# A change to a kernel

A Trainium2 kernel in raw Bass. Each change is traced through the code before it is run; then its result is given, and at the end why.

## The inputs

From the reference program:

~~~python
D_MODEL = 1024
BATCH = 1
SEQ = 512
DEPTH = 2
PLE_DIM = 256
D_FF = 2816
HEAD_DIM = 64
QBLK = 128
NUM_BUCKETS = 32
MAX_DISTANCE = 128
NEG = -1e30
FORCE = 1e6
EPS = 1e-6
NSA_HEADS = 6
NSA_KV_HEADS = 2
NSA_GROUP = NSA_HEADS // NSA_KV_HEADS
CMP_BLOCK = 32
CMP_STRIDE = 16
CMP_HIDDEN = 256
SLC_BLOCK = 64
N_SELECT = 16
WINDOW = 512
DIFF_HEADS = 4
DIFF_QK_DIM = HEAD_DIM // 2
HGRN_HEADS = 6
HGRN_KEY_DIM = 64
HGRN_VAL_DIM = 64
HGRN_CHUNK = 64
NSA_WIDTH = NSA_HEADS * HEAD_DIM
KV_WIDTH = NSA_KV_HEADS * HEAD_DIM
DIFF_WIDTH = DIFF_HEADS * HEAD_DIM
HGRN_WIDTH = HGRN_HEADS * HGRN_VAL_DIM
HGRN_KEY_WIDTH = HGRN_HEADS * HGRN_KEY_DIM
MIX_WIDTH = NSA_WIDTH + DIFF_WIDTH + HGRN_WIDTH
N_BIAS_HEADS = NSA_HEADS + DIFF_HEADS
IN_SIZES = (NSA_WIDTH, KV_WIDTH, KV_WIDTH, KV_WIDTH, KV_WIDTH, KV_WIDTH, KV_WIDTH, NSA_HEADS * 3,
            DIFF_WIDTH, DIFF_WIDTH, DIFF_WIDTH,
            HGRN_KEY_WIDTH, HGRN_KEY_WIDTH, HGRN_WIDTH, HGRN_WIDTH)
~~~

The reference program's inputs, by name, type and shape:

~~~text
x: float32 [1, 512, 1024]
p: float32 [2, 1, 512, 256]
rel_bias: float32 [32, 10]
hgrn_lb_logits: float32 [2, 384]
ffn1_norm: float32 [2, 1024]
ffn1_w_gate: float32 [2, 1024, 2816]
ffn1_w_up: float32 [2, 1024, 2816]
ffn1_w_down: float32 [2, 2816, 1024]
mix_norm: float32 [2, 1024]
w_in: float32 [2, 1024, 3474]
w_out: float32 [2, 1024, 1024]
nsa_q_norm: float32 [2, 64]
nsa_k_norm: float32 [2, 3, 64]
nsa_cmp_pos: float32 [2, 2, 32, 64]
nsa_cmp_w1: float32 [2, 2, 2048, 256]
nsa_cmp_w2: float32 [2, 2, 256, 64]
diff_q_norm: float32 [2, 32]
diff_k_norm: float32 [2, 32]
diff_lambda: float32 [2, 4, 32]
diff_subln: float32 [2, 64]
hgrn_out_norm: float32 [2, 64]
ffn2_norm: float32 [2, 1024]
ffn2_w_gate: float32 [2, 1024, 2816]
ffn2_w_up: float32 [2, 1024, 2816]
ffn2_w_down: float32 [2, 2816, 1024]
ple_norm: float32 [2, 1024]
ple_w_gate: float32 [2, 1024, 1024]
ple_w_proj: float32 [2, 256, 1024]
ple_post_norm: float32 [2, 1024]
~~~

## The kernel

This version passes the check below. Parts that the changes do not touch are left out, as marked.

~~~python
import math
from contextlib import ExitStack
import numpy as np
import concourse.bass as bass
from concourse import mybir
from concourse.alu_op_type import AluOpType as ALU
ACT = mybir.ActivationFunctionType
AX = mybir.AxisListType
F32 = mybir.dt.float32
F32R = mybir.dt.float32r
U32 = mybir.dt.uint32
P = 128
D_MODEL, SEQ, DEPTH, PLE_DIM, D_FF = 1024, 512, 2, 256, 2816
HEAD = 64
# ... lines 15 to 18 left out
CMP_BLOCK, CMP_STRIDE, CMP_HIDDEN = 32, 16, 256
NCMP = SEQ // CMP_STRIDE - 1
CPAD = 32
PAIRS = CMP_BLOCK // 2
DIFF_HEADS, DIFF_QK = 4, 32
HGRN_HEADS = 6
KT = D_MODEL // P
FT = D_FF // P
QT = SEQ // P
THIRDS = ((0, 8), (8, 15), (15, 22))
BIAS_HEADS = NSA_HEADS + DIFF_HEADS
LINE = P + SEQ
WIDE = KT * P
SLOTS = 3
AHEAD = 2
LEVELS = 9
# ... lines 35 to 46 left out
for _name, _n in (("ident", 128), ("ones", 128), ("sum64", 128), ("sum32", 128), ("half", 2), ("quarter", 4),
# ... lines 48 to 50 left out
NCONST = _at
_at = 0
SMALL = {}
for _name, _n in (("gq", 1), ("gdq", 1), ("gsub", 1), ("nlam", 1), ("lam2", 64), ("e", 8),
                  ("max", 3), ("tot", 3), ("rec", 3), ("lb", 6), ("lc", 6), ("li", 6), ("ab", 6), ("rt", 4),
                  ("nm", 16), ("sum", 16), ("coef", 16), ("t01", 3), ("cmax", 24), ("csum", 24), ("ccoef", 24)):
    SMALL[_name] = (_at, _n)
    _at += _n
NSMALL = _at
TILES = ["ck", "cv", "hf0", "hf1", "hf2", "hq0", "hq1", "hq2", "sk", "wk", "nq0", "nq1", "nq2", "dk0", "dk1", "dq0",
# ... lines 61 to 70 stand in the diff
CMP_PART_AT = {0: 2, 1: 3, 2: 3, 3: 4, 4: 5, 5: 6, 6: 7, 7: 8}
def chunk_order():
    order = []
# ... lines 74 to 82 stand in the diff
            order += [(name + "_gate", ft), (name + "_up", ft)]
        for dt in range(KT):
            order += [(name + "_down", dt, third) for third in range(3)]
    order += [("ple_proj", h) for h in range(2)]
    order += [("ple_gate", dt) for dt in range(KT)]
    return order
CHUNKS = chunk_order()
CHUNK = {key: n for n, key in enumerate(CHUNKS)}
NCHUNKS = len(CHUNKS)
EVERY = [(layer, key) for layer in range(DEPTH) for key in CHUNKS]
def chunk_width(key):
    if key[0].startswith("nat"):
        return 2 * NAT[key[0][3]]
# ... lines 96 to 104 left out
class Counts:
    def __init__(self, nc, ctx, known):
        self.nc, self.ctx, self.known, self.layer = nc, ctx, known, 0
        self.sems, self.n, self.seen, self.bank, self.frees, self.slot = {}, {}, {}, {}, {}, {}
        for kind in known.get("kinds", ()):
# ... lines 110 to 114 left out
    def tick(self, kind, *key, frees=None, layer=None):
        key = (self.layer if layer is None else layer, *key)
        self.n[kind] = self.n.get(kind, 0) + 1
        assert (kind, *key) not in self.seen, (kind, *key)
        self.seen[(kind, *key)] = self.n[kind]
        if frees is not None:
            content = (self.layer, frees)
            assert content not in self.frees, content
            self.frees[content] = (kind, *key)
        return self.sem(kind), 1
    def done(self, kind, *key, layer=None):
        if not self.known:
            return self.sem(kind), 1
        return self.sem(kind), self.known["seen"][(kind, self.layer if layer is None else layer, *key)]
# ... lines 129 to 133 left out
    def facts(self):
        return {"kinds": sorted(k for k in self.sems if k != "any"), "seen": self.seen, "frees": self.frees,
                "bank": self.bank, "slot": self.slot}
def layers(nc, a, known):
    nc.disable_value_cache = True
    ctx = ExitStack()
    with ctx:
# ... lines 141 to 150 left out
        xh, xl = sb("xh", [P, KT, SEQ], F32R), sb("xl", [P, KT, SEQ], F32R)
# ... lines 152 to 170 left out
        gates = sb("gates", [P, QT, 18])
# ... lines 172 to 177 left out
        vv = sb("vv", [P, QT, 4, P])
# ... lines 179 to 202 left out
        hv = sb("hv", [P, QT, 3, P])
# ... lines 204 to 231 left out
        def sm(name, k=0, n=1):
            at = SMALL[name][0] + k
            return small[:, at:at + n]
# ... lines 235 to 248 left out
        tick, done, freed = counts.tick, counts.done, counts.freed
        def bank_of(content):
            if not known:
                return main[0]
            which, n = known["bank"][(counts.layer, content)]
            return (main, side)[which][n % 4]
# ... lines 255 to 263 left out
        with nc.Block() as block:
# ... lines 265 to 326 left out
            def _(pe):
                turn, held = {0: 0, 1: 0}, {}
                def take(content, which=1, at=None):
                    if at is None:
                        at = turn[which] % 4
                        turn[which] += 1
                    if (which, at) in held:
                        layer, old = held[which, at]
                        pe.wait_ge(*freed(old, layer=layer))
                    held[which, at] = (counts.layer, content)
                    counts.bank[(counts.layer, content)] = (which, at)
                    return (main, side)[which][at]
                def three(out, lh, ll, rh, rl, start, stop, **kw):
                    nc.tensor.matmul(out, lh, rh, start=start, stop=False, **kw)
                    nc.tensor.matmul(out, lh, rl, start=False, stop=False, **kw)
                    return nc.tensor.matmul(out, ll, rh, start=False, stop=stop, **kw)
                def chunk(key):
                    c, n = counts.layer * NCHUNKS + CHUNK[key], chunk_width(key)
                    pe.wait_ge(*done("weights_lo", c, layer="all"))
                    return wh[:, c % SLOTS, 0:n], wl[:, c % SLOTS, 0:n]
                def from_x(key, stage=None, at=None):
                    out = take(key, 0, at)
                    h, l = chunk(key)
                    for k in range(KT):
                        if stage:
                            pe.wait_ge(*done("x_lo", stage, k))
                        ks = slice(k * P, (k + 1) * P)
                        mm = three(out[:], h[:, ks], l[:, ks], xh[:, k, :], xl[:, k, :], k == 0, k == KT - 1)
                    mm.then_inc(*tick("product", key))
# ... lines 356 to 361 left out
                def head_squares(name, blocks, n=SEQ):
                    out = take(("head_squares", name))
                    pe.wait_ge(*done("head_sq", name))
                    nc.tensor.matmul(out[:, 0:n], const_(blocks), zs[:, slot_of(name) % 2, 0:n], start=True,
                                     stop=True).then_inc(*tick("head_squares", name))
                def ffn(name):
# ... lines 368 to 372 left out
                    for dt in range(KT):
                        out = take((name + "_down", dt), 0)
                        for third, (lo, hi) in enumerate(THIRDS):
                            key = (name + "_down", dt, third)
                            h, l = chunk(key)
                            for f in range(lo, hi):
# ... lines 379 to 381 left out
                                mm = three(out[:], h[:, fs], l[:, fs], ffh[:, f, :], ffl[:, f, :], f == 0,
                                           f == FT - 1)
                            if third < 2:
                                mm.then_inc(*tick("product", key))
                        mm.then_inc(*tick("product", key))
                nat_outs = {}
                def project(group, step):
                    names = GROUP_OF[group]
                    if step < len(names):
# ... lines 391 to 394 left out
                        if name == TILES[1]:
                            out = take("turned")
                            pe.wait_ge(*done("factor", "mix"))
                            for t in range(QT):
                                ts = slice(t * P, (t + 1) * P)
                                mm = nc.tensor.transpose(out[:, ts], rb[:, ts], const_("ident"))
                            mm.then_inc(*tick("turned"))
                    elif group in NAT:
# ... lines 403 to 406 left out
                        for t in range(QT):
                            ts = slice(t * P, (t + 1) * P)
                            for kk in range(2):
                                k, ks = 2 * c + kk, slice(kk * w, (kk + 1) * w)
                                mm = three(nat_outs[group][t][:, 0:w], xh[:, k, ts], xl[:, k, ts], h[:, ks],
                                           l[:, ks], k == 0, k == KT - 1)
                        mm.then_inc(*tick("product", ("nat" + group, c)))
                    if 0 < step <= len(names) and names[step - 1] in NORMED:
                        name = names[step - 1]
                        head_squares(name, "sum32" if name[0] == "d" else "sum64")
                def level(p, lev):
                    g = p * LEVELS + lev
# ... lines 419 to 423 left out
                    outs = [take(("h", p, lev, hh)) for hh in range(2)]
                    if lev < 7:
                        parts = [(t * P, t * P, t * P, P) for t in range(QT)]
                    elif lev == 7:
                        parts = [(t * P, 2 * t * P, (2 * t + 1) * P, P) for t in range(2)]
                    else:
                        parts = [(2 * t * P, t * P, 2 * P, 2 * P) for t in range(2)]
                    for n, (o, s, t, w) in enumerate(parts):
                        for hh in range(2):
                            rows = slice(64 * hh, 64 * hh + 64)
                            first = hf[rows, p, :] if lev < 0 else zv[rows, g % 2, :]
                            second = hq[rows, p, :] if lev < 0 else zv[rows, g % 2, :]
                            mm = nc.tensor.matmul(outs[hh][:, o:o + w], first[:, s:s + P], second[:, t:t + w],
                                                  start=True, stop=True)
                            if n == len(parts) - 1:
                                mm.then_inc(*(tick("hgrn_scores", g, hh) if lev >= 0 else tick("hgrn_same", p, hh)))
                def hgrn_values(p):
                    out = take(("hgrn", p), 0)
                    pe.wait_ge(*freed(("h", p, 6, 1)))
                    pe.wait_ge(*freed(("h", p, 8, 1)))
                    for j in range(QT):
                        for hh in range(2):
                            rows = slice(HEAD * hh, HEAD * hh + HEAD)
                            mm = nc.tensor.matmul(out[rows, j * P:(j + 1) * P], hv[:, j, p, rows],
                                                  sdiag[:, hh, j * P:(j + 1) * P], start=(j == 0),
                                                  stop=False, skip_group_check=True)
                        for hh in range(2):
                            if j < QT - 1:
                                rows = slice(HEAD * hh, HEAD * hh + HEAD)
                                o = (0, 3, 5)[j] * P
                                mm = nc.tensor.matmul(out[rows, (j + 1) * P:SEQ], hv[:, j, p, rows],
# ... lines 455 to 473 stand in the diff
                    kv = k // 4
                    if k % 4 == 0:
                        hidden[kv] = take(("hidden", kv))
                        pe.wait_ge(*done("windows", kv))
                    pe.wait_ge(w1_in[k % W1_SLOTS], 16 * (counts.layer * W1_LOADS[k % W1_SLOTS] + k // W1_SLOTS + 1))
                    for m in range(4 * (k % 4), 4 * (k % 4) + 4):
                        mm = nc.tensor.matmul(hidden[kv][0:n2, 0:CMP_HIDDEN], w2c[:, m, :],
                                              w1[:, k % W1_SLOTS, m % 4, :],
                                              start=(m == 0), stop=(m == PAIRS - 1))
                    mm.then_inc(*tick("cmp_part", k))
                def cmp_turn(kv):
                    out = take(("hiddenT", kv))
                    pe.wait_ge(*done("cmp_gelu", kv))
                    for k in range(2):
                        mm = nc.tensor.transpose(out[:, k * n2:(k + 1) * n2], hid[0:n2, k * P:(k + 1) * P],
                                                 const_("ident")[0:n2, 0:n2])
                    mm.then_inc(*tick("cmp_turned", kv))
                def cmp_make(kv):
                    out = take(("compressed", kv))
                    pe.wait_ge(*freed(("hiddenT", kv)))
                    pe.wait_ge(*done("w2_padded", kv))
                    for g in range(2):
                        for k in range(2):
                            pad = w2p[:, kv, k, 1 - g:3 - g, :].rearrange("p a d -> p (a d)")
                            part = hidT[:, k, g * NCMP:(g + 1) * NCMP]
                            if kv == 0:
                                mm = nc.tensor.matmul(out[:, CPAD * g:CPAD * g + NCMP], pad, part,
                                                      start=(k == 0), stop=(k == 1))
                            else:
                                mm = nc.tensor.matmul(out[CPAD * g:CPAD * g + NCMP, 0:P], part, pad,
                                                      start=(k == 0), stop=(k == 1))
                    mm.then_inc(*tick("cmp_made", kv))
                def group_c():
                    for step in range(STEPS["C"]):
                        project("C", step)
# ... lines 509 to 521 left out
                def compressed_scores():
                    pe.wait_ge(*done("kc"))
                    pe.wait_ge(*done("normed", "nq2", 0))
                    for part, rs in enumerate(((0, 1), (2,))):
                        out = take(("cmp_scores", part))
                        for n, (r, i) in enumerate((r, i) for r in rs for i in range(QT)):
                            mm = nc.tensor.matmul(out[:, n * 2 * CPAD:(n + 1) * 2 * CPAD],
                                                  q[:, r, i * P:(i + 1) * P], kc[:], start=True, stop=True)
                        mm.then_inc(*tick("cmp_scores", part))
                def turn_compressed():
                    pe.wait_ge(*done("cmp_probs"))
                    for r in range(3):
                        out = take(("cmp_turn", r))
                        for i in range(QT):
                            mm = nc.tensor.transpose(out[0:2 * CPAD, i * P:(i + 1) * P], cp[:, r * QT + i, :],
                                                     const_("ident"))
                        mm.then_inc(*tick("cmp_probsT", r))
                def nsa():
                    outs = {}
                    for u in range(8):
# ... lines 542 to 556 left out
                        if u >= 2:
                            r, b = (u - 2) // 2, u % 2
                            for j in range(QT):
                                for g in range(NSA_KV):
                                    rows = slice(HEAD * g, HEAD * g + HEAD)
                                    pe.wait_ge(*freed(("t", u - 2, g, j)))
                                    mm = nc.tensor.matmul(outs[r][rows, j * P:SEQ], vv[:, j, b, rows],
                                                          probsT[g][:, col0(j):col0(j + 1)], start=False,
                                                          stop=False, skip_group_check=True)
                            mm.then_inc(*tick("values_used", u - 2))
# ... lines 567 to 570 left out
                        if 1 <= u <= 6:
                            for j in range(QT):
                                for g in range(NSA_KV):
                                    out = take(("t", u - 1, g, j))
                                    pe.wait_ge(*done("probs_scaled", u - 1, g, QT - 1))
                                    for i in range(j, QT):
                                        at = row0(i) + j * P
                                        mm = nc.tensor.transpose(out[:, i * P:(i + 1) * P],
                                                                 probs[(u - 1) % 2][g][:, at:at + P],
                                                                 const_("ident"))
                                    mm.then_inc(*tick("turned_probs", u - 1, g, j))
# ... lines 582 to 643 left out
                for layer in range(DEPTH):
# ... lines 645 to 652 left out
                    for h2 in range(2):
# ... lines 654 to 656 left out
                        for d in range(4):
                            out = take(("ple_out", 4 * h2 + d), 0)
                            for k in range(2):
                                ks = slice((2 * d + k) * P, (2 * d + k + 1) * P)
                                mm = three(out[:], h[:, ks], l[:, ks], embh[:, k, :], embl[:, k, :], k == 0, k == 1)
                            mm.then_inc(*(tick("product", key) if d == 3 else tick("product", key, d)))
# ... lines 663 to 666 left out
            def _(act):
                at = {"hi": 0, "logs": False}
                def log_tables():
                    if not at["logs"]:
                        nc.scalar.preload_act_table_set("natural_log_exp_and_others")
                        at["logs"] = True
                def split(upto):
                    upto = min(counts.layer * NCHUNKS + upto, len(EVERY) - 1)
                    while at["hi"] <= upto:
                        c = at["hi"]
                        n = chunk_width(EVERY[c][1])
                        act.wait_ge(raw_full[c % SLOTS], 16 * (c // SLOTS + 1))
                        if c >= SLOTS:
                            before, key = EVERY[c - SLOTS]
                            act.wait_ge(*done("product", key, layer=before))
                        nc.scalar.activation(wh[:, c % SLOTS, 0:n], raw[:, c % SLOTS, 0:n],
                                             ACT.Copy).then_inc(*tick("weights_hi", c, layer="all"))
                        at["hi"] += 1
                def split_x(stage, gain, k):
                    nc.scalar.activation(xh[:, k, :], x[:, k, :], ACT.Identity, bias=0.0,
                                         scale=col(gain, k)).then_inc(*tick("x_hi", stage, k))
# ... lines 688 to 695 left out
                def factor(name, out):
                    log_tables()
                    act.wait_ge(*done("squares", name))
                    nc.scalar.activation(out, bank_of(("squares", name))[:], ACT.Ln, bias=const_("eps"),
                                         scale=1.0 / D_MODEL).then_inc(
                                             *tick("factor_ln", name, frees=("squares", name)))
                    act.wait_ge(*done("factor_ln", name))
                    nc.scalar.activation(out, out, ACT.Exp, scale=-0.5).then_inc(*tick("factor", name))
                norm_order = []
                def head_square(name, operand, n=SEQ):
                    k = len(norm_order)
                    if k >= 2:
                        act.wait_ge(*done("head_squares", norm_order[k - 2]))
                    norm_order.append(name)
                    counts.slot[(counts.layer, name)] = k
                    nc.scalar.activation(zs[:, k % 2, 0:n], operand, ACT.Square).then_inc(*tick("head_sq", name))
                def head_factor(name, width, n=SEQ):
                    log_tables()
                    key = ("head_squares", name)
                    k = norm_order.index(name)
                    out = rn[k % 2][:, 0:n]
                    act.wait_ge(*done(*key))
                    if k >= 2:
                        act.wait_ge(*done(*NORM_READER[norm_order[k - 2]]))
                    nc.scalar.activation(out, bank_of(key)[:, 0:n], ACT.Ln, bias=const_("eps"),
                                         scale=1.0 / width).then_inc(*tick("head_ln", name, frees=key))
                    act.wait_ge(*done("head_ln", name))
                    nc.scalar.activation(out, out, ACT.Exp, scale=-0.5).then_inc(*tick("head_factor", name))
                def ffn(name, nxt, gain):
                    for ft in range(FT + 1):
                        at["logs"] = at["logs"] and ft == 0
                        if ft < FT:
# ... lines 728 to 734 left out
                            split(c + 1 + AHEAD)
                        if ft:
                            act.wait_ge(*done("h", name, ft - 1))
                            nc.scalar.activation(ffh[:, ft - 1, :], fu[:, (ft - 1) % 2, :],
                                                 ACT.Copy).then_inc(*tick("h_hi", name, ft - 1))
# ... lines 740 to 743 left out
                        if name == "ffn1" and ft == 1:
                            act.wait_ge(*done("exponents"))
                            nc.scalar.activation(sm("e", 0, 8), sm("e", 0, 8),
                                                 ACT.Exp).then_inc(*tick("exponentials"))
# ... lines 748 to 750 left out
                    for dt in range(KT):
                        for third in range(3):
                            split(CHUNK[(name + "_down", dt, third)] + AHEAD)
# ... lines 754 to 756 left out
                def project(group, step):
                    names = GROUP_OF[group]
                    if step < len(names):
                        name = names[step]
                        split(CHUNK[(name,)] + AHEAD)
                        if name == TILES[0]:
                            factor("mix", rb[:])
                        if name in NORMED:
                            act.wait_ge(*done("scaled", name))
                            head_square(name, z[:, Z_SLOT[name], :])
                    else:
                        split(CHUNK[("nat" + group, step - len(names))] + AHEAD)
# ... lines 769 to 796 stand in the diff
                        act.wait_ge(*done("log_forget", p - 1))
                    f = hf[:, p, :]
                    act.wait_ge(*done("scaled", f"hf{p}"))
                    nc.scalar.activation(ta[:], f, ACT.Abs).then_inc(*tick("forget", p, 0))
                    act.wait_ge(*done("forget", p, 0))
                    nc.scalar.activation(ta[:], ta[:], ACT.Exp, scale=-1.0).then_inc(*tick("forget", p, 1))
                    act.wait_ge(*done("forget", p, 1))
                    nc.scalar.activation(ta[:], ta[:], ACT.Ln,
                                         bias=const_("one")).then_inc(*tick("forget", p, 2))
                    act.wait_ge(*done("log_gap", p))
                    nc.scalar.activation(tb[:], tb[:], ACT.Abs).then_inc(*tick("forget", p, 3))
                    act.wait_ge(*done("forget", p, 3))
                    nc.scalar.activation(tb[:], tb[:], ACT.Exp, scale=-1.0).then_inc(*tick("forget", p, 4))
# ... lines 810 to 813 left out
                    nc.scalar.activation(f, f, ACT.Exp).then_inc(*tick("forget", p, 6))
                def decay(g):
                    p, lev = g // LEVELS, g % LEVELS
                    e = ev[:, g % 2, :]
                    if lev < 7:
                        act.wait_ge(*done("exponent", g, 1))
                        nc.scalar.activation(e, e, ACT.Exp).then_inc(*tick("decay", p, lev))
# ... lines 821 to 828 left out
                    for t in range(QT):
                        ts = slice(t * P, (t + 1) * P)
                        if t in before:
                            ins = nc.scalar.activation(e[:, ts], c[:, ts], ACT.Exp, bias=before[t],
                                                       scale=-1.0)
                        else:
                            ins = nc.scalar.activation(e[:, ts], c[:, ts], ACT.Exp, bias=behind[t])
                        ins.then_inc(*(tick("decay", p, lev) if t == QT - 1 else tick("decay", p, lev, t)))
                def far_scores(p, lev):
                    parts = ((0, 0, 1), (5, 1, 2)) if lev == 7 else ((1, 0, 2), (3, 2, 4))
                    for hh in range(2):
                        key = ("h", p, lev, hh)
                        act.wait_ge(*done("hgrn_scores", p * LEVELS + lev, hh))
                        if p:
                            act.wait_ge(*done("hgrn_values", p - 1))
                        else:
                            act.wait_ge(*done("log_forget", 2))
                        for n, (to, lo, hi) in enumerate(parts):
                            nc.scalar.activation(
                                soff[:, hh, to * P:(to + hi - lo) * P], bank_of(key)[:, lo * P:hi * P],
                                ACT.Copy).then_inc(*tick("far_scores", p, lev, hh, n,
                                                         frees=key if n else None))
# ... lines 851 to 873 stand in the diff
                    act.wait_ge(*done("decayed", 3 * LEVELS - 1, 1))
                    act.wait_ge(line_out, 16)
                    act.dma_start(biasA[:], bias_lines(0, NSA_HEADS)).then_inc(bias_in[0], 16)
                    hgrn_square(2)
                def load_w1(k):
                    act.dma_start(w1[:, k % W1_SLOTS], a["cmp_w1"][counts.layer, k // 4, k % 4]).then_inc(
                        w1_in[k % W1_SLOTS], 16)
                def load_compression():
                    act.wait_ge(*done("product", ("ffn1_down", KT - 1, 2)))
                    act.wait_ge(*done("h_lo", "ffn1", FT - 1))
# ... lines 884 to 886 left out
                def shift_pairs(kv):
                    act.wait_ge(*done("scaled", ("ck", "cv")[kv]))
# ... lines 889 to 892 left out
                def cmp_gelu(kv):
                    act.wait_ge(*done("cmp_part", 4 * kv + 3))
                    nc.scalar.activation(hid[0:2 * NCMP, :], bank_of(("hidden", kv))[0:2 * NCMP, 0:CMP_HIDDEN],
                                         ACT.Gelu_apprx_tanh).then_inc(
                                             *tick("cmp_gelu", kv, frees=("hidden", kv)))
                    at["logs"] = False
                def group_c():
                    load_compression()
                    for step in range(STEPS["C"]):
                        project("C", step)
# ... lines 903 to 917 left out
                        if step == 8:
                            act.wait_ge(*done("scaled", "hq2"))
# ... lines 920 to 927 left out
                def keep_compressed():
                    for r in range(3):
                        act.wait_ge(*done("cmp_probsT", r))
                        nc.scalar.activation(mixed[0:2 * CPAD, r, :], bank_of(("cmp_turn", r))[0:2 * CPAD, :],
                                             ACT.Copy).then_inc(*tick("cmp_kept", r, frees=("cmp_turn", r)))
                def turned(u):
                    for j in (0, 2):
                        for g in range(NSA_KV):
# ... lines 936 to 938 left out
                            nc.scalar.activation(probsT[g][:, col0(j):col0(j + 1)],
                                                 bank_of(("t", u, g, j))[:, j * P:SEQ],
                                                 ACT.Copy).then_inc(*tick("probsT_a", u, g, j,
                                                                          frees=("t", u, g, j)))
                def nsa():
                    act.dma_start(biasB[:], bias_lines(NSA_HEADS, DIFF_HEADS)).then_inc(bias_in[1], 16)
                    for u in range(8):
# ... lines 946 to 953 left out
                        if u >= 3 and u % 2 == 1:
                            r = (u - 3) // 2
                            act.wait_ge(*done("values_used", 2 * r + 1))
                            nc.scalar.activation(mixed[:, r, :], bank_of(("nsa", r))[:],
                                                 ACT.Copy).then_inc(*tick("mixed", r, frees=("nsa", r)))
# ... lines 959 to 964 left out
                def diff():
                    for n in range(DIFF_HEADS + 1):
# ... lines 967 to 975 left out
                        if n == 0:
                            act.wait_ge(*done("scaled", "hg2"))
# ... lines 978 to 1063 left out
            def _(dve):
                at = {"lo": 0}
                def split(upto):
                    upto = min(counts.layer * NCHUNKS + upto, len(EVERY) - 1)
                    while at["lo"] <= upto:
                        c = at["lo"]
                        n = chunk_width(EVERY[c][1])
                        dve.wait_ge(*done("weights_hi", c, layer="all"))
                        nc.vector.tensor_tensor(wl[:, c % SLOTS, 0:n], raw[:, c % SLOTS, 0:n],
                                                wh[:, c % SLOTS, 0:n], ALU.subtract).then_inc(
                                                    *tick("weights_lo", c, layer="all"))
                        at["lo"] += 1
# ... lines 1076 to 1181 left out
                def scaled(name, out):
                    dve.wait_ge(*done("product", (name,)))
                    nc.vector.tensor_tensor(out, bank_of((name,))[:], rb[:],
                                            ALU.mult).then_inc(*tick("scaled", name, frees=(name,)))
                def normed(name):
                    zz = z[:, Z_SLOT[name], :]
                    dve.wait_ge(*done("head_factor", name))
                    dve.wait_ge(*done("scaled", name))
                    t = int(name[-1]) if name[-1].isdigit() else 0
                    if name[:2] == "nq":
                        outs = [(q[:, t, :], sm("gq"))]
                    elif name[:2] == "dq":
                        outs = [(dq[:, t, :], sm("gdq"))]
                    elif name in ("sk", "wk"):
                        b = ("sk", "wk").index(name)
                        outs = [(kk[:, b, :], col("nk", 1 + b))]
                    else:
                        outs = [(dk[:, t, :], col("dk"))]
                    for n, (out, gain) in enumerate(outs):
                        key = ("normed", name, n - len(outs) + 1)
                        nc.vector.scalar_tensor_tensor(out=out, in0=zz, scalar=gain,
                                                       in1=rn[slot_of(name) % 2][:], op0=ALU.mult,
                                                       op1=ALU.mult).then_inc(*tick(*key))
                def project(group, step):
                    names = GROUP_OF[group]
                    if step < len(names):
                        name = names[step]
                        split(CHUNK[(name,)] + AHEAD)
                        if name == TILES[0]:
                            dve.wait_ge(*done("factor", "mix"))
                        if name[:2] in ("hf", "hq"):
                            scaled(name, {"hf": hf, "hq": hq}[name[:2]][:, int(name[2]), :])
                        elif name in ("ck", "cv"):
                            scaled(name, ckv[:, ("ck", "cv").index(name), :])
                        else:
                            scaled(name, z[:, Z_SLOT[name], :])
                        if name == TILES[1]:
                            dve.wait_ge(*done("turned"))
                            nc.vector.tensor_copy(sm("rt", 0, 4), bank_of("turned")[:, 0:SEQ:P]).then_inc(
                                *tick("factor_turned", frees="turned"))
                    elif group in NAT:
                        split(CHUNK[("nat" + group, step - len(names))] + AHEAD)
                    if 0 < step <= len(names) and names[step - 1] in NORMED:
                        normed(names[step - 1])
                def forget_gate(p, half):
# ... lines 1227 to 1244 left out
                    for t in range(QT):
                        ts = slice(t * P, (t + 1) * P)
# ... lines 1247 to 1266 left out
                def keep(p, lev):
                    V = nc.vector
                    for hh in range(2):
                        out = sdiag[:, hh, :].rearrange("p (t s) -> p t s", t=QT)
                        key = ("h", p, lev, hh)
                        src = bank_of(key)[:].rearrange("p (t s) -> p t s", t=QT)
                        if lev < 0:
                            dve.wait_ge(*done("hgrn_same", p, hh))
                            if p:
                                dve.wait_ge(*done("hgrn_values", p - 1))
                            eye = const_("ident")[:, None, :].broadcast_to([P, QT, P])
                            ins = V.tensor_tensor(out, src, eye, ALU.mult)
                        else:
                            dve.wait_ge(*done("hgrn_scores", p * LEVELS + lev, hh))
# ... lines 1281 to 1284 left out
                        ins.then_inc(*tick("near_scores", p, lev, hh, frees=key))
                def branch_gates():
                    V = nc.vector
                    dve.wait_ge(*done("gate_exp"))
                    link(V.tensor_scalar(gates[:], gates[:], 1.0, None, ALU.add))
                    link(V.reciprocal(gates[:], gates[:]))
                    link(V.tensor_scalar(gates[:, 0, 0:18:3], gates[:, 0, 0:18:3], const_("live"), None,
                                         ALU.mult))
                def hgrn():
                    for p in range(3):
                        for lev in range(-1, LEVELS):
                            g = p * LEVELS + lev
                            if lev >= 0:
# ... lines 1298 to 1309 stand in the diff
                                compressed_probs()
                def out_norm(key, tile, gain, kind, n):
                    dve.wait_ge(*done("head_factor", key))
                    nc.vector.scalar_tensor_tensor(out=mixed[:, tile, :], in0=bank_of(key)[:], scalar=gain,
                                                   in1=rn[slot_of(key) % 2][:], op0=ALU.mult, op1=ALU.mult).then_inc(
                                                       *tick(kind, n, frees=key))
                n2 = 2 * NCMP
                def cmp_windows(kv):
                    V = nc.vector
                    dve.wait_ge(shift_in[kv], 64 * (counts.layer + 1))
# ... lines 1320 to 1327 left out
                def cmp_hidden(kv):
# ... lines 1329 to 1331 left out
                    nc.vector.tensor_copy(hidT[:].rearrange("p k n -> p (k n)"),
                                          bank_of(("hiddenT", kv))[:, 0:2 * n2]).then_inc(
                                              *tick("hidT", kv, frees=("hiddenT", kv)))
                def group_c():
                    V = nc.vector
                    for step in range(STEPS["C"]):
                        project("C", step)
# ... lines 1339 to 1353 left out
                        if step == 6:
# ... lines 1355 to 1357 left out
                            V.tensor_copy(kv3, o[:, 0:2 * CPAD].rearrange("p (g n) -> p g n", g=2)[:, :, 0:NCMP]
                                          ).then_inc(*tick("kc_raw", frees=("compressed", 0)))
                        if step == 8:
                            dve.wait_ge(*done("kc_raw"))
                            dve.wait_ge(*done("head_factor", "kc"))
# ... lines 1363 to 1377 left out
                def compressed_scores():
                    V = nc.vector
                    mask = const_("cmask")
                    for part, (r0, nr) in enumerate(((0, 2), (2, 1))):
                        dve.wait_ge(*done("cmp_scores", part))
                        w = QT * 2 * CPAD
                        V.tensor_tensor(cp[:, r0 * QT:(r0 + nr) * QT, :].rearrange("p (r i) n -> p r (i n)", r=nr),
                                        bank_of(("cmp_scores", part))[:, 0:nr * w].rearrange(
                                            "p (r n) -> p r n", r=nr),
                                        mask[:, None, :].broadcast_to([P, nr, w]), ALU.add).then_inc(
                                            *tick("cmp_masked", part, frees=("cmp_scores", part)))
                    flat = cp[:].rearrange("p a (g n) -> p (a g) n", g=2)
                    dve.wait_ge(*done("cmp_masked", 1))
                    link(V.tensor_reduce(sm("cmax", 0, 24), flat, AX.X, ALU.max))
                    V.tensor_tensor(flat, flat, sm("cmax", 0, 24)[:, :, None].broadcast_to([P, 24, CPAD]),
                                    ALU.subtract).then_inc(*tick("cmp_minus_max"))
# ... lines 1394 to 1606 left out
    distance = SEQ - 1 - np.arange(LINE)
# ... lines 1608 to 1611 left out
    for lev in range(7):
# ... lines 1613 to 1632 left out
    parts = {**cut, "nq": nq}
# ... lines 1634 to 1639 left out
    for group, list_ in (("C", ("hi", "ng")), ("A", ("sv", "wv", "dv"))):
# ... lines 1641 to 1684 left out
~~~

## The check

Each version is built for the chip and then run in the instruction-level simulator with its race detector on. The run must end, and the outputs must be finite and agree with the reference within bounds. A version can fail by a data race, a semaphore race, a deadlock, NaN or inf, wrong values, a read of memory that it has not written, or a refusal by the build. The simulator fills memory that was never written with NaN and refuses most reads of bytes that still belong to an earlier tile.

## Change 1, to the kernel above

~~~diff
--- before.py
+++ after.py
@@ -61,10 +61,23 @@
          "dq1", "hg0", "hg1", "hg2"]
 NORMED = ["sk", "wk", "nq0", "nq1", "nq2", "dk0", "dk1", "dq0", "dq1"]
 Z_SLOT = {name: n % 3 for n, name in enumerate(TILES[8:])}
-GROUP_OF = {"C": TILES[0:8], "A": TILES[8:13], "B": TILES[13:20]}
+GROUP_OF = {"C": TILES[0:8], "A": ["nq0", "nq1", "nq2", "sk", "wk"], "B": TILES[13:20]}
 NAT = {"C": 402, "A": 512}
-STEPS = {"C": 12, "A": 9}
-BESIDE_HGRN = {(0, 1): 0, (0, 4): 1, (0, 8): 2, (1, 1): 3, (1, 5): 4, (2, 0): 5, (2, 2): 6, (2, 5): 7, (2, 8): 8}
+STEPS = {"C": 12}
+NAT_SLOTS = 8
+FIRST_SLOT, LAST_SLOT = 9, 26
+def slot_parts():
+    names, n = GROUP_OF["A"], LAST_SLOT - FIRST_SLOT + 1
+    units = [(name, k) for name in names for k in range(KT)]
+    parts, last = {}, {}
+    for s in range(n):
+        for name, k in units[len(units) * s // n:len(units) * (s + 1) // n]:
+            parts.setdefault(FIRST_SLOT + s, {}).setdefault(name, []).append(k)
+            last[name] = FIRST_SLOT + s
+    return parts, last
+PARTS, LAST_PART = slot_parts()
+def tiles_after(slot, distance):
+    return [name for name in GROUP_OF["A"] if LAST_PART[name] + distance == slot]
 BESIDE_NSA = {0: (0,), 1: (1, 2), 2: (3,), 3: (4,), 4: (5,), 5: (6,)}
 W1_SLOTS = 3
 W1_LOADS = [len(range(b, 8, W1_SLOTS)) for b in range(W1_SLOTS)]
@@ -74,9 +87,9 @@
     for name in ("ffn1", "mix", "ffn2"):
         if name == "mix":
             for group in "CAB":
-                order += [(tile,) for tile in GROUP_OF[group]]
-                if group in NAT:
-                    order += [("nat" + group, c) for c in range(4)]
+                nat = [("nat" + group, c) for c in range(4)] if group in NAT else []
+                own = [(tile,) for tile in GROUP_OF[group]]
+                order += nat + own if group == "A" else own + nat
             order += [("wout", dt) for dt in range(KT)]
             continue
         for ft in range(FT):
@@ -455,19 +468,48 @@
                                                       soff[:, hh, o:o + (QT - 1 - j) * P], start=False,
                                                       stop=False, skip_group_check=True)
                     mm.then_inc(*tick("hgrn_values", p))
+                def natural_half(c, half):
+                    w = NAT["A"]
+                    if c == 0 and half == 0:
+                        nat_outs["A"] = [take(("natA", t, "out"), 0) for t in range(QT)]
+                    h, l = chunk(("natA", c)) if half == 0 else nat_outs["chunk"]
+                    nat_outs["chunk"] = h, l
+                    k, ks = 2 * c + half, slice(half * w, (half + 1) * w)
+                    for t in range(QT):
+                        ts = slice(t * P, (t + 1) * P)
+                        mm = three(nat_outs["A"][t][:, 0:w], xh[:, k, ts], xl[:, k, ts], h[:, ks], l[:, ks],
+                                   k == 0, k == KT - 1)
+                    if half:
+                        mm.then_inc(*tick("product", ("natA", c)))
+                opened = {}
+                def tile_part(name, ks):
+                    if ks[0] == 0:
+                        opened[name] = (take((name,), 0), *chunk((name,)))
+                    out, h, l = opened[name]
+                    for k in ks:
+                        w = slice(k * P, (k + 1) * P)
+                        mm = three(out[:], h[:, w], l[:, w], xh[:, k, :], xl[:, k, :], k == 0, k == KT - 1)
+                    if ks[-1] == KT - 1:
+                        mm.then_inc(*tick("product", (name,)))
                 def hgrn():
-                    for p in range(3):
-                        for lev in range(-1, LEVELS):
-                            level(p, lev)
-                            if p and lev == 0:
-                                head_squares(("hgrn", p - 1), "sum64")
-                            if (p, lev) in BESIDE_HGRN:
-                                project("A", BESIDE_HGRN[p, lev])
-                            if (p, lev) == (2, 2):
-                                compressed_scores()
-                            if (p, lev) == (2, 7):
-                                turn_compressed()
-                        hgrn_values(p)
+                    for slot in range(3 * (LEVELS + 1)):
+                        p, lev = slot // (LEVELS + 1), slot % (LEVELS + 1) - 1
+                        level(p, lev)
+                        if p and lev < 0:
+                            hgrn_values(p - 1)
+                        if p and lev == 0:
+                            head_squares(("hgrn", p - 1), "sum64")
+                        if slot < NAT_SLOTS:
+                            natural_half(slot // 2, slot % 2)
+                        for name, ks in PARTS.get(slot, {}).items():
+                            tile_part(name, ks)
+                        for name in tiles_after(slot, 2):
+                            head_squares(name, "sum32" if name[0] == "d" else "sum64")
+                        if (p, lev) == (2, 2):
+                            compressed_scores()
+                        if (p, lev) == (2, 7):
+                            turn_compressed()
+                    hgrn_values(2)
                 n2 = 2 * NCMP
                 hidden = {}
                 def cmp_part(k):
@@ -769,28 +811,22 @@
                     if 0 < step <= len(names) and names[step - 1] in NORMED:
                         name = names[step - 1]
                         head_factor(name, DIFF_QK if name[0] == "d" else HEAD)
-                    if group in NAT and step == len(names) + 3:
+                    if step == len(names) + 3:
                         act.wait_ge(*done("product", ("nat" + group, 3)))
                         act.wait_ge(*done("factor_turned"))
                         for t in range(QT):
                             key = ("nat" + group, t, "out")
                             o = bank_of(key)
-                            if group == "C":
-                                nc.scalar.activation(hv[:, t, :, :], o[:, 0:3 * P].rearrange(
-                                    "p (a d) -> p a d", a=3), ACT.Copy, scale=sm("rt", t)).then_inc(
-                                        *tick("values", "C", t, 0))
-                                nc.scalar.activation(gates[:, t, :], o[:, 384:402], ACT.Copy,
-                                                     scale=sm("rt", t)).then_inc(
-                                                         *tick("values", "C", t, 3, frees=key))
-                            else:
-                                nc.scalar.activation(vv[:, t, :, :], o[:].rearrange("p (a d) -> p a d", a=4),
-                                                     ACT.Copy, scale=sm("rt", t)).then_inc(
-                                                         *tick("values", "A", t, frees=key))
-                        if group == "C":
-                            log_tables()
-                            act.wait_ge(*done("values", "C", QT - 1, 3))
-                            nc.scalar.activation(gates[:], gates[:], ACT.Exp,
-                                                 scale=-1.0).then_inc(*tick("gate_exp"))
+                            nc.scalar.activation(hv[:, t, :, :], o[:, 0:3 * P].rearrange(
+                                "p (a d) -> p a d", a=3), ACT.Copy, scale=sm("rt", t)).then_inc(
+                                    *tick("values", "C", t, 0))
+                            nc.scalar.activation(gates[:, t, :], o[:, 384:402], ACT.Copy,
+                                                 scale=sm("rt", t)).then_inc(
+                                                     *tick("values", "C", t, 3, frees=key))
+                        log_tables()
+                        act.wait_ge(*done("values", "C", QT - 1, 3))
+                        nc.scalar.activation(gates[:], gates[:], ACT.Exp,
+                                             scale=-1.0).then_inc(*tick("gate_exp"))
                 def forget_gate(p):
                     log_tables()
                     if p:
@@ -851,23 +887,41 @@
                 def hgrn_square(p):
                     act.wait_ge(*done("hgrn_values", p))
                     head_square(("hgrn", p), bank_of(("hgrn", p))[:])
+                def natural_values(ts):
+                    act.wait_ge(*done("product", ("natA", 3)))
+                    for t in ts:
+                        key = ("natA", t, "out")
+                        nc.scalar.activation(vv[:, t, :, :], bank_of(key)[:].rearrange("p (a d) -> p a d", a=4),
+                                             ACT.Copy, scale=sm("rt", t)).then_inc(
+                                                 *tick("values", "A", t, frees=key))
                 def hgrn():
                     log_tables()
                     for p in range(3):
                         for lev in range(-1, LEVELS):
                             g = p * LEVELS + lev
+                            slot = g + p + 1
                             if lev >= 0 and g + 2 < 3 * LEVELS:
                                 decay(g + 2)
                             if p and lev == -1:
                                 hgrn_square(p - 1)
-                            if p and lev == 0:
+                            if p and lev == 1:
                                 head_factor(("hgrn", p - 1), HEAD)
                             if lev >= 7:
                                 far_scores(p, lev)
+                            if slot < NAT_SLOTS and slot % 2 == 0:
+                                split(CHUNK[("natA", slot // 2)] + AHEAD)
+                            if slot in (NAT_SLOTS, NAT_SLOTS + 1):
+                                natural_values(((0, 1), (2, 3))[slot - NAT_SLOTS])
+                            for name, ks in PARTS.get(slot, {}).items():
+                                if ks[0] == 0:
+                                    split(CHUNK[(name,)] + AHEAD)
+                            for name in tiles_after(slot, 3):
+                                head_factor(name, DIFF_QK if name[0] == "d" else HEAD)
+                            for name in tiles_after(slot, 1):
+                                act.wait_ge(*done("scaled", name))
+                                head_square(name, z[:, Z_SLOT[name], :])
                             if (p, lev) == (2, 7):
                                 keep_compressed()
-                            if (p, lev) in BESIDE_HGRN:
-                                project("A", BESIDE_HGRN[p, lev])
                             if (p, lev) == (2, 4):
                                 act.wait_ge(*done("cmp_minus_max"))
                                 nc.scalar.activation(cp[:], cp[:], ACT.Exp).then_inc(*tick("cmp_exp"))
@@ -1298,12 +1352,20 @@
                                 exponents(g + 2)
                             if lev < 7:
                                 keep(p, lev)
-                            if p and lev == 0:
+                            if p and lev == 1:
                                 out_norm(("hgrn", p - 1), 4 + p, col("hout"), "hgrn_out", p - 1)
                             if (p, lev) == (0, 0):
                                 branch_gates()
-                            if (p, lev) in BESIDE_HGRN:
-                                project("A", BESIDE_HGRN[p, lev])
+                            slot = g + p + 1
+                            for name in tiles_after(slot, 1):
+                                scaled(name, z[:, Z_SLOT[name], :])
+                            if slot < NAT_SLOTS and slot % 2 == 0:
+                                split(CHUNK[("natA", slot // 2)] + AHEAD)
+                            for name, ks in PARTS.get(slot, {}).items():
+                                if ks[0] == 0:
+                                    split(CHUNK[(name,)] + AHEAD)
+                            for name in tiles_after(slot, 3):
+                                normed(name)
                             if (p, lev) == (2, 3):
                                 compressed_scores()
                             if (p, lev) == (2, 5):
~~~

### Trace

1. The hunks, in order.
- Constants: `GROUP_OF["A"]` becomes nq0, nq1, nq2, sk, wk. `PARTS`/`LAST_PART` are new, with slots 9 to 26. `BESIDE_HGRN` goes.
- `chunk_order`: natA chunks precede A's tiles. This touches the `wh`/`wl` rings of 3 slots.
- PE: `natural_half`, `tile_part` (`main` banks), and a flat 30-slot `hgrn`. `hgrn_values(p - 1)` now follows `level(p, -1)`. `head_squares` and compressed work take `side` banks.
- ACT `project`: in its natural-values branch only group C is kept.
- ACT `hgrn`: `natural_values` (writes `vv`), splits, squares at distance 1, factors at distance 3, and the hgrn factor at lev 1.
- DVE `hgrn`: `scaled` at distance 1, `normed` at distance 3, splits, and `out_norm` at lev 1.

2. `slot_parts` by hand: 40 units over n = 18. Trip s=0 gives units 0..1 in slot 9. Trip s=7 gives 15..16 in slot 16 (nq1 k7, nq2 k0). Trip s=17 gives 37..39 in slot 26. `LAST_PART` is nq0 12, nq1 16, nq2 19, sk 23, wk 26. Distance 3 gives 15, 19, 22, 26, 29. Slot 29 is (2, 8), so every tile is handled inside the loop.

3. Does the weight ring block? ACT splits chunk c+2 after the product of c-1. Slot 2 needs natA0 (PE slot 1), and slot 9 needs natA3 (slot 7). Slot 16 needs nq1, whose product ticks in PE slot 16 before nq2 opens, and nq2's weights were split at slot 9. Slot 23 needs sk, ticked in PE slot 23 before `compressed_scores`. None of these PE points needs a later ACT instruction.

4. `main` banks: natA takes b0..b3, nq0 b0, hgrn0 b1, nq1 b2, nq2 b3, hgrn1 b0, sk b1, wk b2, hgrn2 b3. nq0 in slot 9 needs natA t0, which `natural_values` frees at ACT slot 8. hgrn1 in slot 20 needs nq0, freed by `scaled` in DVE slot 13. sk needs hgrn0, freed by `out_norm` in slot 12. All of these waits refer backwards.

5. Is `rt` still ordered for `natural_values`, with its wait removed? ACT already executed `act.wait_ge(*done("factor_turned"))` in group C of the same layer, so the values have landed. `vv` bytes have their writer under the same `values` key.

6. `z` slots are nq0 2, nq1 0, nq2 1, sk 0, wk 1. `scaled("sk")` at DVE slot 24 waits for sk's `product`, which PE ticks after taking slot 22's banks, freed by a `keep` that DVE issues after `normed("nq1")` at slot 19, whose wait on `head_factor` also implies that the ACT square has read `z`. The pair nq2/wk behaves alike: 22 before 27.

7. Norm order on ACT: hgrn0, nq0, nq1, hgrn1, nq2, sk, wk, hgrn2. In slot 20 `hgrn_square(1)` precedes nq2's square; in slot 22 the hgrn1 factor precedes nq2's. The k-2 reader for sk is hgrn1's `out_norm` (slot 22), and for wk it is nq2's `normed` (slot 22). The `zs` and `rn` parities are protected.

8. Can moving `hgrn_values` let `sdiag` be overwritten? `keep(p, -1)` waits `done("hgrn_values", p - 1)`, and `far_scores` has the same wait. PE issues those values after `level(p, -1)`, whose banks depend on far scores of pair p-1 and, for p = 2, also on nq1's `head_ln` in ACT slot 19, already reached. That closes.

9. `side` banks, where every take does `at = turn[which] % 4` and then `pe.wait_ge(*freed(old, layer=layer))`. A first case is slot 11: level(1,-1) holds 0,1 relative, level(1,0) 2,3, and the hgrn0 squares 0. Level(1,1) takes 1,2 and level(1,2) takes 3,0. Slot 13 then waits for the `head_ln` of ACT slot 12, whose earlier waits need only PE slots up to 12. No cycle.
A middle case is slot 21: the level takes X,X+1, hgrn1 squares X+2, nq2 squares X+3. Slot 22 takes X,X+1, freed by `keep`. Slot 23 takes X+2,X+3, freed by ACT slot 22. It closes too.

10. The last case is slot 28, (2, 7). Call the banks Y..Y+3 from its first take.
- `level(2, 7)` takes Y, Y+1.
- `tiles_after(28, 2)` is wk, so `head_squares("wk")` takes Y+2.
- `turn_compressed` takes three: Y+3, Y (freed by `far_scores(2, 7)` at ACT slot 28), Y+1 (likewise).
- In slot 29 `level(2, 8)` takes Y+2. Its holder is `("head_squares", "wk")`.

11. Who frees that holder? Only `*tick("head_ln", name, frees=key)` in `head_factor("wk")`. ACT calls it from `for name in tiles_after(slot, 3)`, and 26 + 3 = 29, so it sits in slot 29. Before it in the same ACT slot stands `if lev >= 7: far_scores(p, lev)`, with `act.wait_ge(*done("hgrn_scores", p * LEVELS + lev, hh))`, here g = 26. That tick comes from the matmuls of `level(2, 8)`, which PE issues after the take's wait.

12. Might another order break the cycle? PE program order is level 8's take, then its matmuls. ACT program order is `far_scores(2, 8)`, then `head_ln` of wk. A wait blocks its queue, and the Trainium skill's PSUM page describes the ScalarE queue as strict FIFO, so `head_ln` cannot pass. The ring result does not depend on where Y starts: one squares take plus three turn takes is exactly four. Printed lines show no additional side take between them. PE waits for `head_ln` of wk, while ACT waits for `hgrn_scores` 26.

13. Does an earlier failure come first? Readers of `kk` in `nsa` (lines 542 to 556) are left out. sk and wk are now normed after nq2, so a reader leaning on nq2's wait would be unordered, but nothing printed shows that, and `nsa` lies past the blocked slot. DVE slot 29 also stops, since `normed("wk")` needs the same factor. The packing of weights by key is likewise unseen.

14. Weighing: the slot 29 cycle is certain on every schedule and arises in layer 0. The possible `kk` race is only unproven and lies later. The forecast is that PE and ACT wait on each other for ever in slot 29.

Verdict before the run: it deadlocks (chance of passing: 3 in 100).

### Result

The version deadlocked.

~~~text
DeadlockException: Deadlock detected!
simulate(): machine quiescent with 5 timeline(s) still parked — deadlock:
  Core 0: ACT waits for PE, PE waits for ACT.
  Core 0: ACT is stuck at I-13471 (EventSemaphore, just before kernel.py:883): hgrn_scores (Sem184) is 52 and must be >= 53. PE I-3874 (Matmult, kernel.py:449) would add 1, but comes 3 instructions after I-3871, where PE is stuck; 55 more instructions would add to it.
  Core 0: PE is stuck at I-3871 (EventSemaphore, just before kernel.py:449): head_ln (Sem178) is 7 and must be >= 8. ACT I-13480 (Activation, kernel.py:762) would add 1, but comes 7 instructions after I-13471, where ACT is stuck; 22 more instructions would add to it.
  Core 0: SP is stuck at I-317 (DMACopy, kernel.py:295): weights_lo (Sem224) is 91 and must be >= 92. DVE I-16856 (TensorTensor, kernel.py:1126) would add 1, but comes 19 instructions after I-16836, where DVE is stuck; 272 more instructions would add to it.
  Core 0: PL is stuck at I-995 (EventSemaphore, just before kernel.py:317): product (Sem209) is 89 and must be >= 256. PE I-3941 (Matmult, kernel.py:355) would add 1, but comes 60 instructions after I-3871, where PE is stuck; 286 more instructions would add to it.
  Core 0: DVE is stuck at I-16836 (EventSemaphore, just before kernel.py:1256): head_factor (Sem177) is 7 and must be >= 8. ACT I-13482 (Activation, kernel.py:765) would add 1, but comes 8 instructions after I-13471, where ACT is stuck; 22 more instructions would add to it.
~~~

## Why change 1 failed

Another version passed the same check. Against the failing version:

~~~diff
--- before.py
+++ after.py
@@ -906,6 +906,8 @@
                                 hgrn_square(p - 1)
                             if p and lev == 1:
                                 head_factor(("hgrn", p - 1), HEAD)
+                            for name in tiles_after(slot, 3):
+                                head_factor(name, DIFF_QK if name[0] == "d" else HEAD)
                             if lev >= 7:
                                 far_scores(p, lev)
                             if slot < NAT_SLOTS and slot % 2 == 0:
@@ -915,8 +917,6 @@
                             for name, ks in PARTS.get(slot, {}).items():
                                 if ks[0] == 0:
                                     split(CHUNK[(name,)] + AHEAD)
-                            for name in tiles_after(slot, 3):
-                                head_factor(name, DIFF_QK if name[0] == "d" else HEAD)
                             for name in tiles_after(slot, 1):
                                 act.wait_ge(*done("scaled", name))
                                 head_square(name, z[:, Z_SLOT[name], :])
~~~

The cycle comes from code order. In PE slot 28, `level(2, 7)` takes side banks Y and Y+1, `head_squares` for wk (26 + 2 = 28) takes Y+2, and `turn_compressed` takes Y+3, Y and Y+1. In slot 29, `level(2, 8)` gets Y+2, and `pe.wait_ge(*freed(old, layer=layer))` waits for wk's `head_ln`.

In the failing version ACT issues that `head_ln` in `tiles_after(slot, 3)`, below `far_scores(p, lev)`. `far_scores(2, 8)` first waits for `hgrn_scores` of g = 26. Each g ticks twice, so its first tick is 2·26 + 1 = 53, the value in the message ("is 52 and must be >= 53"). PE I-3874 would give it, but PE is parked at I-3871, where `head_ln` is 7 and must be 8. ACT I-13480 would give that, but ACT is parked at I-13471. DVE, SP and PL wait downstream.

The repair moves the `head_factor` loop above `far_scores`. Wk's squares come from PE slot 28, so ACT can free Y+2 before it waits on slot 29. This cures the cycle.

The deciding rule, that a wait blocks its in-order queue, comes from the Trainium skill's PSUM page (ScalarE queue strict FIFO) and the message. A chip would hang as well, since its hang page names unsatisfiable semaphore waits as a cause; not run there.

The trace in hindsight. The forecast was right. Steps 10 to 12 decided it, and the message names the same pair: PE on `head_ln`, ACT on `hgrn_scores`.

Recounted: `LAST_PART` 12, 16, 19, 23, 26; wk's squares in slot 28, its factor in slot 29; one squares take and three turn takes make four, so the ring returns to the squares bank. These hold.

Step 9 tested two cases and not the lone squares of nq0, nq1 and sk in slots 14, 18 and 25; recounted, their banks return in slots 16, 20 and 27, after ACT slots 15, 19 and 26, so they close. In ACT slot 19 `far_scores(1, 8)` also stands above nq1's factor, but it waits only for PE slot 19.

Step 13 rested on left-out `nsa` lines. Its `kk` doubt named no fault; DVE's order is the same in the passing version, which passed the race detector. Step 12 likewise relied on printed side takes only.

To carry over. When work is interleaved over a rotating PSUM ring, find who frees each bank that a slot retakes, and check that this release stands, on its own in-order queue, above any wait for work that the taking engine issues only after that take; test the slots with extra takes, such as those where two side jobs coincide.
